# A change to a kernel

A Trainium2 kernel in Tile for eight cores. Each change is traced through the code before it is run; then its result is given, and at the end why.

## The inputs

From the reference program:

~~~python
D_MODEL = 1024
BATCH = 1
SEQ = 256
DEPTH = 2
GLA_HEADS = 4
GLA_KEY = D_MODEL // 2
GLA_VAL = D_MODEL
GLA_DK = GLA_KEY // GLA_HEADS
GLA_DV = GLA_VAL // GLA_HEADS
GLA_GATE_RANK = 16
GLA_TAU = 16.0
GLA_CHUNK = 64
GLA_SPLITS = (GLA_KEY, GLA_KEY, GLA_VAL, GLA_VAL, GLA_GATE_RANK)
GLA_COLS = 2 * GLA_KEY + 2 * GLA_VAL + GLA_GATE_RANK
RWKV_DIM = D_MODEL // 2
RWKV_HEAD = 64
RWKV_HEADS = RWKV_DIM // RWKV_HEAD
RWKV_DECAY_RANK = 64
RWKV_A_RANK = 64
RWKV_G_RANK = 128
RWKV_SPLITS = (RWKV_DIM, RWKV_DECAY_RANK, RWKV_DIM, RWKV_DIM, RWKV_A_RANK, RWKV_G_RANK)
RWKV_COLS = 3 * RWKV_DIM + RWKV_DECAY_RANK + RWKV_A_RANK + RWKV_G_RANK
RWKV_LN_EPS = 64e-5
N_IN = GLA_COLS + RWKV_COLS + 2 * D_MODEL
FFN_DIM = ((8 * D_MODEL // 3 + 255) // 256) * 256
N_EXPERTS = 8
MOE_TOP_K = 2
MOE_FFN = 7 * D_MODEL // 2
N_DENSE = (DEPTH + 1) // 2
N_MOE = DEPTH // 2
NORM_EPS = 1e-6
kernel_name = 'hybrid_gla_rwkv7_moe_adaln'
~~~

The reference program's inputs, by name, type and shape, before any split over the cores:

~~~text
x: bfloat16 [1, 256, 1024]
c: bfloat16 [1, 1024]
w_ada: bfloat16 [2, 1024, 6144]
b_ada: bfloat16 [2, 6144]
ln1_g: bfloat16 [2, 1024]
ln2_g: bfloat16 [2, 1024]
w_in: bfloat16 [2, 1024, 6928]
gla_alpha_up: bfloat16 [2, 16, 512]
gla_alpha_b: bfloat16 [2, 512]
gla_norm_g: bfloat16 [2, 1024]
gla_w_o: bfloat16 [2, 1024, 1024]
rwkv_mu: bfloat16 [2, 1792]
rwkv_w0: bfloat16 [2, 512]
rwkv_w2: bfloat16 [2, 64, 512]
rwkv_a0: bfloat16 [2, 512]
rwkv_a2: bfloat16 [2, 64, 512]
rwkv_g2: bfloat16 [2, 128, 512]
rwkv_k_k: bfloat16 [2, 512]
rwkv_k_a: bfloat16 [2, 512]
rwkv_r_k: bfloat16 [2, 8, 64]
rwkv_lnx_g: bfloat16 [2, 512]
rwkv_lnx_b: bfloat16 [2, 512]
rwkv_w_o: bfloat16 [2, 512, 1024]
w_out: bfloat16 [2, 1024, 1024]
ffn_w1: bfloat16 [1, 1024, 2816]
ffn_w3: bfloat16 [1, 1024, 2816]
ffn_w2: bfloat16 [1, 2816, 1024]
moe_router: bfloat16 [1, 1024, 8]
moe_w1: bfloat16 [1, 8, 1024, 3584]
moe_w3: bfloat16 [1, 8, 1024, 3584]
moe_w2: bfloat16 [1, 8, 3584, 1024]
lnf_g: bfloat16 [1024]
~~~

## The kernel

This version passes the check below. Parts that the changes do not touch are left out, as marked.

~~~python
import math
from concourse import mybir, bass
from concourse.masks import make_identity
from concourse.kernels.custom_comms import mesh
A = mybir.AluOpType
F = mybir.ActivationFunctionType
BF = mybir.dt.bfloat16
F32 = mybir.dt.float32
HF = mybir.dt.float16
X = mybir.AxisListType.X
G8 = [list(range(8))]
ALL = ("core_a", "core_b", "hbm")
KAP = 0.5 * math.exp(-0.5)
NM = 9
H0 = 16
def input_shard_spec():
    s = {}
    for n in ("ln1_g", "ln2_g", "gla_norm_g", "rwkv_w0", "rwkv_a0", "rwkv_k_k", "rwkv_k_a", "rwkv_lnx_g", "rwkv_lnx_b"):
        s[n] = (None, ALL)
    for n in ("rwkv_w2", "rwkv_a2", "rwkv_g2", "gla_w_o", "rwkv_w_o", "w_out", "ffn_w1", "ffn_w3", "ffn_w2"):
        s[n] = (None, None, ALL)
    s["x"] = (None, None, ALL)
# ... lines 23 to 30 left out
def kernel(tc, ins, outs):
    nc = tc.nc
    V, S, P, D, Q = nc.vector, nc.scalar, nc.gpsimd, nc.sync, nc.tensor
# ... lines 34 to 38 left out
    cst = tc.sbuf_pool(name="cst", bufs=1)
# ... lines 40 to 42 left out
    with cst as cst, wts as wts, act as act, psp as psp:
        cnt = [0]
        def ps(tag="ps"):
            cnt[0] += 1
            return psp.tile([128, 512], F32, name=f"ps{cnt[0]}", tag=tag, bufs=5 if tag == "ps" else 3)
        CLS = ((64, "s64", 14), (256, "s256", 2), (512, "s512", 8), (1024, "s1k", 10), (2048, "s2k", 5), (4160, "s4k", 4))
        MCLS = ((64, "m64", 4), (256, "m256", 8), (512, "m512", 18), (1024, "m1k", 15), (1040, "mlam", 2))
        GCLS = ((256, "g256", 4), (512, "g512", 12), (1024, "g1k", 14))
        mix = [None]
        def at(shape, dt, name, bufs=1, cls=CLS):
            n = math.prod(shape[1:]) * (4 if dt == F32 else 2)
            cnt[0] += 1
            for lim, tag, b in cls:
                if n <= lim:
                    return (act if cls is CLS else mix[0]).tile(shape, dt, name=f"{name}_{cnt[0]}", tag=tag, bufs=b)
        def mt(shape, dt, name):
            return at(shape, dt, name, cls=MCLS)
        def gt(shape, dt, name):
            return at(shape, dt, name, cls=GCLS)
        with tc.manual_schedule(engines={mybir.EngineType.Activation, mybir.EngineType.PE, mybir.EngineType.Pool}):
            ident = cst.tile([128, 128], BF, name="ident")
            make_identity(nc, ident[:])
            mhalf = cst.tile([128, 2], F32, name="mhalf")
            V.memset(mhalf[:], -0.5)
            ones_f = cst.tile([128, 64], F32, name="ones_f")
            V.memset(ones_f[:], 1.0)
            identf = cst.tile([128, 128], F32, name="identf")
            V.tensor_copy(identf[:], ident[:])
            ones_b = cst.tile([128, 128], BF, name="ones_b")
            V.memset(ones_b[:], 1.0)
            zb = cst.tile([128, 128], BF, name="zb")
            V.memset(zb[:], 0.0)
            k8 = cst.tile([8, 128], BF, name="k8")
            V.memset(k8[:], 1.0 / 1024.0)
            c64 = cst.tile([64, 64], BF, name="c64")
            V.memset(c64[:], 1.0 / 64.0)
            cen = cst.tile([64, 64], BF, name="cen")
            V.tensor_tensor(out=cen[:], in0=ident[:64, :64], in1=c64[:], op=A.subtract)
            mstr = cst.tile([128, 2, 128], F32, name="mstr")
            minc = cst.tile([128, 2, 128], F32, name="minc")
            mlow = cst.tile([128, 2, 128], F32, name="mlow")
            ustr = cst.tile([128, 128], BF, name="ustr")
            smask = cst.tile([128, 256], F32, name="smask")
            eps6 = cst.tile([128, 1], F32, name="eps6")
            eps5 = cst.tile([128, 1], F32, name="eps5")
            epsl = cst.tile([128, 1], F32, name="epsl")
            iota = cst.tile([128, 256], F32, name="iota")
            pr = cst.tile([8, 8], F32, name="pr")
            prb = cst.tile([8, 8], F32, name="prb")
            sel8 = cst.tile([8, 128], BF, name="sel8")
            ones8 = cst.tile([8, 128], F32, name="ones8")
            oh = cst.tile([8, 1], F32, name="oh")
# ... lines 95 to 115 left out
            def after(x, y, sync=True):
                c = mybir.DependencyClass.Sync if sync else mybir.DependencyClass.NoSync
                tc.add_manual_dep(x.ins, y.ins.name, mybir.DependencyInfo(c, mybir.DependencyReason.DATA), reason="order")
            xtok = act.tile([128, 2, 128], BF, name="xtok")
            vrs = [cst.tile([128, 128], BF, name=f"vr{i}") for i in range(4)]
# ... lines 121 to 125 left out
            def vload(g, name, src, n, w=128, c0=0, new=True, eng=None):
                if new:
                    row[name] = (g, nrow[g])
                    nrow[g] += n
                r = row[name][1]
                (eng or P).dma_start(out=vrs[g][r:r + n, c0:c0 + w], in_=src)
            def bada(g, l, q, eng):
                vload(g, f"bada{l}", ins["b_ada"][l].rearrange("(s c) -> s c", s=6)[:, bass.ds(q * 128, 128)], 6, eng=eng)
# ... lines 134 to 138 left out
            MU = [("rk", [(0, True, 64), (576, True, 64)]), ("vw", [(1088, True, 64), (512, False, 64)]), ("ad", [(1600, False, 64)]),
                  ("gd", [(1664, False, 128)])]
            for nm, parts in MU:
                c0 = 0
                for i, (o, dyn, w) in enumerate(parts):
                    sl = bass.ds(ppid * 64 + o, w) if dyn else slice(o, o + w)
                    vload(1, "mu" + nm, ins["rwkv_mu"][:, sl], 2, w, c0, i == 0)
                    c0 += w
            for nm in ("k_k", "w0", "a0"):
                vload(1, nm, ins["rwkv_" + nm][:, :], 2, 64)
            def late_q():
                def add(name, src, w):
                    row[name] = (3, nrow[3])
                    nrow[3] += 2
                    r = row[name][1]
                    queue.append(lambda: (vrs[3][r:r + 2, 0:w], src))
                for nm in ("k_a", "lnx_g", "lnx_b"):
                    add(nm, ins["rwkv_" + nm][:, :], 64)
                add("r_k", ins["rwkv_r_k"][:, 0, :], 64)
                add("alb", ins["gla_alpha_b"][:, :], 128)
                add("gng", ins["gla_norm_g"][:, :], 128)
                add("ln2", ins["ln2_g"][:, :], 128)
            row["bada1"], row["lnf"] = (2, 0), (2, 6)
            nrow[2] = 7
            rtb = cst.tile([128, 8], BF, name="rtb")
            queue = []
            issued = []
            def pump(n, gate=None, depth=4):
                for _ in range(min(n, len(queue))):
                    dst, src = queue.pop(0)()
                    i = D.dma_start(out=dst, in_=src)
                    if issued:
                        after(i, issued[-1], False)
                    if gate is not None:
                        after(i, gate)
                        gate = None
                    if len(issued) >= depth and dst.free_size() > 128:
                        after(i, issued[-depth])
                    issued.append(i)
            wada = [None, None]
            ada_r = {}
            def ada_q(ss):
                def mk(s_):
                    def f():
                        if wada[0] is None:
                            wada[0] = wts.tile([128, 8, 2, 128], BF, name="wada0", tag="moe", bufs=NM)
                        return wada[0][:, :, s_, :], ins["w_ada"][0].rearrange("(k p) c -> p k c", p=128)[:, :, bass.ds(spid * 128 + s_ * 1024, 128)]
                    return f
                queue.extend(mk(s_) for s_ in ss)
            def ada_block_q(l, i, base, n):
                def mk(h):
                    def f():
                        if (l, i) not in ada_r:
                            ada_r[l, i] = wts.tile([128, 8, 128 * n], BF, name=f"wadr{l}{i}", tag="moe", bufs=NM)
                        return ada_r[l, i][:, 4 * h:4 * h + 4, :], ins["w_ada"][l].rearrange("(k p) c -> p k c", p=128)[:, 4 * h:4 * h + 4, bass.ds(spid * 128 * (4 if l == 0 else 6) + base, 128 * n)]
                    return f
                queue.extend([mk(0), mk(1)])
            def small_q():
                queue.append(lambda: (vrs[2][0:6, :], ins["b_ada"][1].rearrange("(s c) -> s c", s=6)[:, bass.ds(spid * 128, 128)]))
                queue.append(lambda: (vrs[2][6:7, :], ins["lnf_g"][:].unsqueeze(0)))
                queue.append(lambda: (rtb[:], ins["moe_router"][0]))
            win = [None, None]
            WCOL = {"k": (64, 3088 + 576, 64, 64), "r": (0, 3088, 64, 64), "wd": (192, 3088 + 512, 0, 64), "v": (128, 3088 + 1088, 64, 64),
# ... lines 202 to 204 left out
            WA = ("k", "r", "wd", "v", "ad", "pa", "gd")
            WB = ("ga", "gb", "pg", "vg", "kg", "q")
            def win_q(l, names):
                def mk(nm, h):
                    def f():
                        if win[l] is None:
                            win[l] = wts.tile([128, 8, 1280], BF, name=f"win{l}", tag="win")
                        d0, s0, mul, w = WCOL[nm]
                        sl = slice(s0, s0 + w) if mul == 0 else bass.ds((spid // 2) * 128 + s0, w) if mul < 0 else bass.ds(spid * mul + s0, w)
                        ks = slice(0, 8) if h is None else slice(4 * h, 4 * h + 4)
                        return win[l][:, ks, d0:d0 + w], ins["w_in"][l].rearrange("(k p) c -> p k c", p=128)[:, ks, sl]
                    return f
                for nm in names:
                    queue.extend([mk(nm, 0), mk(nm, 1)] if l == 1 and WCOL[nm][3] == 128 else [mk(nm, None)])
            lw = [{}, {}]
            LW = {"w2": ([64, 64], lambda l: ins["rwkv_w2"][l]), "a2": ([64, 64], lambda l: ins["rwkv_a2"][l]),
# ... lines 221 to 224 left out
            def lw_q(l, names):
                def mk(nm):
                    def f():
                        shp, src = LW[nm]
                        lw[l][nm] = wts.tile(shp, BF, name=f"{nm}{l}", tag=nm, bufs=1 if nm in ("wo", "rwo", "wout") else 2)
                        return lw[l][nm][:], src(l)
                    return f
                queue.extend(mk(nm) for nm in names)
            MT = [(0, 128), (128, 128), (256, 96)]
            fw = {}
            def ffn_q():
                def one(nm):
                    def f(h):
                        def g():
                            if nm not in fw:
                                fw[nm] = wts.tile([128, 8, 352], BF, name="f" + nm, tag="moe", bufs=NM)
                            return fw[nm][:, 4 * h:4 * h + 4, :], ins["ffn_" + nm][0].rearrange("(k p) c -> p k c", p=128)[:, 4 * h:4 * h + 4, :]
                        return g
                    return [f(0), f(1)]
                def two(j, m0, M):
                    def f():
                        if "w2" not in fw:
                            fw["w2"] = wts.tile([128, 3, 8, 128], BF, name="fw2", tag="moe", bufs=NM)
                        return fw["w2"][:M, j, :, :], ins["ffn_w2"][0].rearrange("(r q) c -> q r c", r=8)[m0:m0 + M]
                    return f
# ... lines 250 to 252 left out
            MSUB = 4
            def moe_src(n, fc, i):
                k0, kn = i * 8 // MSUB, 8 // MSUB
                if n == "w2":
                    src = ins["moe_w2"][0, 0][fc * 512:(fc + 1) * 512, :].rearrange("(f p) c -> p f c", p=128)
                    return slice(k0 // 2, (k0 + kn) // 2), src[:, k0 // 2:(k0 + kn) // 2, :]
                return slice(k0, k0 + kn), ins["moe_" + n][0, 0].rearrange("(k p) c -> p k c", p=128)[:, k0:k0 + kn, fc * 512:(fc + 1) * 512]
            def moe_tile(n, fc):
                shp = [128, 4, 1024] if n == "w2" else [128, 8, 512]
                nmox[0] += 1
                if NM < nmox[0] <= NM + 5:
                    return mox[0].tile(shp, BF, name=f"m{n}{fc}", tag="mox", bufs=5)
                return wts.tile(shp, BF, name=f"m{n}{fc}", tag="moe", bufs=NM)
            def moe_q(fc):
                def mk(n, i):
                    def f():
                        if (n, fc) not in mw:
                            if fc == 2 and n != "w1":
                                t = wts.tile([128, 2, 8, 512], BF, name="mwin", tag="win")
                                mw["w3", fc], mw["w2", fc] = t[:, 0, :, :], t[:, 1, :, :].rearrange("p k c -> p (k c)").rearrange("p (f c) -> p f c", f=4)
                            else:
                                mw[n, fc] = moe_tile(n, fc)[:]
                        sl, src = moe_src(n, fc, i)
                        return mw[n, fc][:, sl, :], src
                    return f
# ... lines 278 to 284 left out
            FREE = len(queue)
# ... lines 286 to 307 left out
            def columns(g):
                n = nrow[g]
                pv = ps()
                Q.matmul(pv[:, 0:n], lhsT=vrs[g][:n, :], rhs=ident[:n, :n], start=True, stop=True)
                vec = cst.tile([128, n], F32, name=f"vec{g}")
                V.tensor_copy(vec[:], pv[:, 0:n])
                hlf = cst.tile([128, n], F32, name=f"hlf{g}")
                V.tensor_scalar(out=hlf[:], in0=vec[:], scalar1=0.5, scalar2=None, op0=A.mult)
                t = {"vec": vec, "hlf": hlf}
                if g & 1:
                    t["omv"] = cst.tile([128, n], F32, name=f"omv{g}")
                    V.tensor_scalar(out=t["omv"][:], in0=vec[:], scalar1=-1.0, scalar2=1.0, op0=A.mult, op1=A.add)
                    t["omh"] = cst.tile([128, n], F32, name=f"omh{g}")
                    V.tensor_scalar(out=t["omh"][:], in0=vec[:], scalar1=-0.5, scalar2=1.0, op0=A.mult, op1=A.add)
                tabs[g] = t
            def vc(name, l=0, n=128, t="vec", a=0):
                g, r = row[name]
                return tabs[g][t][a:n, r + l:r + l + 1]
# ... lines 326 to 331 left out
            rkb = [cst.tile([64, 64], HF, name=f"rkb{l}") for l in range(2)]
            cth = cst.tile([128, 8], F32, name="cth")
            S.activation(out=cth[:], in_=tabs[0]["vec"][:, 0:8], func=F.Tanh, scale=0.5)
            cact = cst.tile([128, 8], HF, name="cact")
            V.scalar_tensor_tensor(out=cact[:], in0=cth[:], scalar=1.0, in1=tabs[0]["hlf"][:, 0:8], op0=A.add, op1=A.mult)
            mod = cst.tile([128, 2, 6], F32, name="mod")
            def adaln_first():
                for s_ in (1, 0):
                    pm = ps()
                    for k in range(8):
                        Q.matmul(pm[:, 0:1], lhsT=wada[0][:, k, s_, :], rhs=cact[:, k:k + 1], start=k == 0, stop=k == 7)
                    V.tensor_scalar(out=mod[:, 0, s_:s_ + 1], in0=pm[:, 0:1], scalar1=vc("bada0", s_), scalar2=None, op0=A.add)
            def adaln_rest(l):
                nb, s0 = (4, 2) if l == 0 else (6, 0)
                pm = ps()
                for i in range(nb):
                    t, o = (ada_r[0, 0], i) if l == 0 else (ada_r[1, i // 3], i % 3)
                    for k in range(8):
                        Q.matmul(pm[:, i:i + 1], lhsT=t[:, k, o * 128:(o + 1) * 128], rhs=cact[:, k:k + 1], start=k == 0, stop=k == 7)
                mo = cst.tile([128, nb], F32, name=f"mo{l}")
                V.tensor_copy(mo[:], pm[:, 0:nb])
                moA = cst.tile([128, 8, nb], F32, name=f"moA{l}")
                allgather(moA[:], mo[:], "R p f -> S p R f")
                g, r = row[f"bada{l}"]
                mv = moA[:].rearrange("p r s -> p (r s)").rearrange("p (s b) -> p s b", b=8)[:, :, bass.ds(vpid, 1)].rearrange("p s o -> p (s o)")
                V.tensor_tensor(out=mod[:, l, s0:6], in0=mv, in1=tabs[g]["vec"][:, r + s0:r + 6], op=A.add)
            gp = cst.tile([128, 4], F32, name="gp")
            gh = cst.tile([128, 4], F32, name="gh")
            def gains(l, i):
                s_, nm = ((1, "ln1"), (4, "ln2"))[i]
                V.scalar_tensor_tensor(out=gp[:, 2 * l + i:2 * l + i + 1], in0=mod[:, l, s_:s_ + 1], scalar=1.0, in1=vc(nm, l), op0=A.add, op1=A.mult)
            def gate_half(l):
                V.tensor_scalar(out=gh[:, 2 * l:2 * l + 1], in0=mod[:, l, 2:3], scalar1=0.5, scalar2=None, op0=A.mult)
            LN_SET, EXP_SET = "natural_log_exp_and_others", "exp_and_others"
            def allgather(dst, src, pat, sizes=None, stream=None):
                mesh.tile_mesh_allgather_device(tc, dst, src, pat, sizes, replica_groups=G8, stream=stream)
            NW = 19
            def rstd(xT, nm, nw=NW):
                sq = at([128, 256], BF, "sq", 2)
                S.activation(out=sq[:], in_=xT[:], func=F.Square)
                S.preload_act_table_set(LN_SET)
                p1 = ps()
                Q.matmul(p1[0:1, 0:256], lhsT=ones_b[:, 0:1], rhs=sq[:], start=True, stop=True)
                ss = at([1, 256], BF, "ss", 2)
                V.tensor_copy(ss[:], p1[0:1, 0:256])
                ss8 = at([8, 256], BF, "ss8", 2)
                allgather(ss8[:], ss[:], "R p f -> S (R p) f")
                warm(6)
                p2 = ps()
                Q.matmul(p2[:, 0:256], lhsT=k8[:], rhs=ss8[:], start=True, stop=True)
                warm(nw)
                lg = at([128, 256], F32, "lnms", 2)
                S.activation(out=lg[:], in_=p2[:, 0:256], func=F.Ln, bias=eps6[:, 0:1])
                rs = at([128, 256], F32, "rs", 2)
                S.activation(out=rs[:], in_=lg[:], func=F.Exp, scale=-0.5)
                return rs
            hT = [act.tile([128, 8, 272], HF, name="hT")] * 2
            for h in hT[:1]:
                V.memset(h[:, :, H0 - 1:H0], 0.0)
            def normed(l, which, nw=NW):
                i = 2 * l + which
                rs = rstd(xT_cur[0], f"{l}{which}", nw)
                xg = at([128, 256], F32, "xg", 2)
                P.tensor_scalar(out=xg[:], in0=xT_cur[0][:], scalar1=gp[:, i:i + 1], scalar2=None, op0=A.mult)
                xs = at([128, 256], F32, "xs", 2)
                V.tensor_tensor(out=xs[:], in0=xg[:], in1=rs[:], op=A.mult)
                hm = at([128, 256], HF, "hm", 2)
                sh = mod[:, l, 3 * which:3 * which + 1]
                V.tensor_scalar(out=hm[:], in0=xs[:], scalar1=sh, scalar2=None, op0=A.add)
                return xs, hm, sh
            xT_cur = [xT]
            wz = cst.tile([128, 256], BF, name="wz")
            V.memset(wz[:], 0.0)
            def warm(n):
                p = ps()
                for _ in range(n):
                    Q.matmul(p[:, 0:256], lhsT=ident[:], rhs=wz[:], start=True, stop=True)
            ts = lambda j: slice(j * 128, (j + 1) * 128)
            def halves(t):
                return t.rearrange("p (j t) -> p j t", j=2)
            def chunks(t):
                return t.rearrange("p (c t) -> p c t", t=64)
            def mixer(l):
                w, d = win[l], lw[l]
                _, hm, _ = normed(l, 0)
                h = hT[0]
                allgather(h[:, :, H0:H0 + 256], hm[:], "R p f -> S p R f")
                S.preload_act_table_set(EXP_SET)
                if l == 0:
                    late_consts()
                def proj(c0, M):
                    p = ps()
                    first = None
                    for k in range(8):
                        i = Q.matmul(p[:M, 0:257], lhsT=w[:, k, c0:c0 + M], rhs=h[:, k, H0 - 1:H0 + 256], start=k == 0, stop=k == 7)
                        first = first or i
                    return p, first
                def gproj(p, a_, c0):
                    for k in range(8):
                        i = Q.matmul(p[:, a_ * 256:a_ * 256 + 256], lhsT=w[:, k, c0:c0 + 128], rhs=h[:, k, H0:H0 + 256], start=k == 0, stop=k == 7)
                    return i
                def shift_tmp(p, nm, M):
                    t = mt([128, 256], F32, "shtmp")
                    S.activation(out=t[:M], in_=p[:M, 1:257], func=F.Identity, scale=vc("mu" + nm, l, M, "omv"))
                    return t
                def shifted(o, p, t, nm, a, b):
                    V.scalar_tensor_tensor(out=o, in0=p[a:b, 0:256], scalar=vc("mu" + nm, l, b, "vec", a), in1=t[a:b, :], op0=A.mult, op1=A.add)
                p_rk, first = proj(0, 128)
                pump(N0 if l == 0 else N3, first)
                if l == 0:
                    columns(1)
                t = shift_tmp(p_rk, "rk", 128)
                kT = mt([64, 256], F32, "kT")
                shifted(kT[:], p_rk, t, "rk", 64, 128)
                sqk = mt([64, 256], BF, "sqk")
                S.activation(out=sqk[:], in_=kT[:], func=F.Square, scale=vc("k_k", l, 64))
                rT = mt([64, 256], F32, "rT")
                p_vw, _ = proj(128, 128)
                t2 = shift_tmp(p_vw, "vw", 128)
                vw = mt([128, 256], HF, "vw")
                shifted(vw[:], p_vw, t2, "vw", 0, 128)
                vb = vw[0:64, :]
                twd = mt([64, 256], HF, "twd")
                S.activation(out=twd[:], in_=vw[64:128, :], func=F.Tanh)
                if l == 0:
                    columns(3)
                    for i in range(2):
                        V.tensor_scalar(out=rkb[i][:], in0=ones_b[:64, :64], scalar1=vc("r_k", i, 64), scalar2=None, op0=A.mult)
                p_ad, _ = proj(384, 80)
                t3 = shift_tmp(p_ad, "ad", 64)
                p_gab = ps("pg")
                gproj(p_gab, 0, 1024)
                warm(3)
                pss = ps()
                for j in range(2):
                    Q.matmul(pss[:, j:j + 1], lhsT=sqk[:, ts(j)], rhs=ones_b[:64, 0:1], start=True, stop=True)
                ssm = mt([128, 2], F32, "ssm")
                V.tensor_scalar(out=ssm[:], in0=pss[:, 0:2], scalar1=1e-24, scalar2=None, op0=A.max)
                inv = mt([128, 2], F32, "inv")
                P.tensor_tensor(out=inv[:], in0=ssm[:], in1=mhalf[:], op=A.pow)
                dgi = mt([128, 2, 128], F32, "dgi")
                pz = ps()
                Q.matmul(pz[:64, 0:256], lhsT=d["w2"][:], rhs=twd[:], start=True, stop=True)
                thw = mt([64, 256], F32, "thw")
                S.activation(out=thw[:], in_=pz[:64, 0:256], func=F.Tanh, scale=0.5, bias=vc("w0", l, 64, "hlf"))
                d1 = mt([64, 256], F32, "d1")
                V.tensor_scalar(out=d1[:], in0=thw[:], scalar1=1.0, scalar2=None, op0=A.add)
                cl = mt([64, 256], F32, "cl")
                V.tensor_tensor_scan(out=cl[:], data0=smask[:64, :], data1=d1[:], initial=0.0, op0=A.mult, op1=A.add)
                adb = mt([64, 256], HF, "adb")
                shifted(adb[:], p_ad, t3, "ad", 0, 64)
                p_gd, _ = proj(256, 128)
                pza = ps()
                Q.matmul(pza[:64, 0:256], lhsT=d["a2"][:], rhs=adb[:], start=True, stop=True)
                tha = mt([64, 256], F32, "tha")
                S.activation(out=tha[:], in_=pza[:64, 0:256], func=F.Tanh, scale=0.5, bias=vc("a0", l, 64, "hlf"))
                pab = gt([16, 256], HF, "pab")
                S.activation(out=pab[:], in_=p_ad[64:80, 1:257], func=F.Copy)
                LamX = mt([64, 4, 65], F32, "LamX")
                V.memset(LamX[:, :, 0:1], 1.0)
                Lam, Lamp = LamX[:, :, 1:65], LamX[:, :, 0:64]
                S.activation(out=Lam, in_=chunks(cl[:]), func=F.Exp, scale=-KAP)
                iLam = mt([64, 256], F32, "iLam")
                S.activation(out=iLam[:], in_=cl[:], func=F.Exp, scale=KAP)
                V.tensor_tensor(out=dgi[:], in0=identf[:].unsqueeze(1).to_broadcast([128, 2, 128]),
                                in1=inv[:].unsqueeze(2).to_broadcast([128, 2, 128]), op=A.mult)
                gproj(p_gab, 1, 1152)
                pin = ps()
                for j in range(2):
                    Q.matmul(pin[:64, ts(j)], lhsT=ones_f[:], rhs=dgi[:, j, :], start=True, stop=True)
                t4 = shift_tmp(p_gd, "gd", 128)
                kkn = mt([64, 256], F32, "kkn")
                V.scalar_tensor_tensor(out=kkn[:], in0=kT[:], scalar=vc("k_k", l, 64), in1=pin[:64, 0:256], op0=A.mult, op1=A.mult)
                AR = mt([64, 2, 2, 128], BF, "AR")
                def seg(ap):
                    return ap.rearrange("p (j c) t -> p j c t", j=2)
                def arv(a_):
                    return AR[:, :, a_, :].rearrange("p j (c t) -> p j c t", c=2)
                V.scalar_tensor_tensor(out=arv(0), in0=seg(chunks(kkn[:])), scalar=-1.0, in1=seg(Lamp), op0=A.mult, op1=A.mult)
                av = mt([64, 256], F32, "av")
                P.tensor_scalar(out=av[:], in0=tha[:], scalar1=0.5, scalar2=0.5, op0=A.mult, op1=A.add)
                ai = mt([64, 256], F32, "ai")
                P.tensor_tensor(out=ai[:], in0=av[:], in1=iLam[:], op=A.mult)
                bh = mt([64, 256], BF, "bh")
                V.tensor_tensor(out=bh[:], in0=kkn[:], in1=ai[:], op=A.mult)
                kf = mt([64, 256], F32, "kf")
                P.tensor_scalar(out=kf[:], in0=tha[:], scalar1=vc("k_a", l, 64, "hlf"), scalar2=vc("k_a", l, 64, "omh"), op0=A.mult, op1=A.add)
                kp = mt([64, 256], F32, "kp")
                P.tensor_tensor(out=kp[:], in0=kT[:], in1=kf[:], op=A.mult)
                kh = mt([64, 256], BF, "kh")
                pz2 = ps("pg")
                Q.matmul(pz2[:, 0:256], lhsT=d["aup"][:], rhs=pab[:], start=True, stop=True)
                azb = gt([128, 256], F32, "azb")
                S.activation(out=azb[:], in_=pz2[:, 0:256], func=F.Abs, bias=vc("alb", l))
                p_g = ps("pg")
                gproj(p_g, 0, 896)
                pA = ps()
                for j in range(2):
                    Q.matmul(pA[:, j * 128:(j + 1) * 128], lhsT=bh[:, ts(j)], rhs=AR[:, j, 0, :], start=True, stop=True)
                for j in range(2):
                    Q.matmul(pA[:, 256 + j * 128:384 + j * 128], lhsT=AR[:, j, 0, :], rhs=bh[:, ts(j)], start=True, stop=True)
                Y = mt([128, 2, 128], HF, "Y")
# ... lines 534 to 558 left out
                G = {}
                def g1():
                    V.scalar_tensor_tensor(out=sil[:], in0=thp[:], scalar=1.0, in1=p_g[:, 0:256], op0=A.add, op1=A.mult)
                    lz = gt([128, 256], F32, "lz")
                    S.activation(out=lz[:], in_=ez[:], func=F.Ln, bias=1.0)
                    la = gt([128, 256], F32, "la")
                    P.tensor_tensor(out=la[:], in0=mnz[:], in1=lz[:], op=A.subtract)
                    bc = gt([128, 256], F32, "bc")
                    V.tensor_tensor_scan(out=bc[:], data0=smask[:], data1=la[:], initial=0.0, op0=A.mult, op1=A.add)
                    G["bc"] = bc
                def g2():
# ... lines 570 to 575 left out
                    kd = gt([128, 256], BF, "kd")
                    ebl = chunks(eb[:])[:, :, 63:64].to_broadcast([128, 4, 64])
                    P.tensor_tensor(out=chunks(kd[:]), in0=chunks(ke[:]), in1=ebl, op=A.mult)
                    qe = gt([128, 256], BF, "qe")
# ... lines 580 to 595 left out
                def g4(n):
# ... lines 597 to 604 left out
                    if n == 0:
                        V.tensor_copy(gn[:], pkv)
                    else:
                        V.scalar_tensor_tensor(out=gn[:], in0=G["gS"][:], scalar=G["eb"][:, n * 64 + 63:n * 64 + 64], in1=pkv, op0=A.mult, op1=A.add)
                    G["gS"] = gn
# ... lines 610 to 612 left out
                def g5():
                    sqo = gt([128, 256], BF, "sqo")
                    pO = ps("pg")
                    for j in range(2):
                        Q.matmul(pO[:, ts(j)], lhsT=G["vk"][:, j, :], rhs=G["att"][:, j, :], start=True, stop=False)
                        for hf_ in range(2):
                            n = 2 * j + hf_
                            if n:
                                Q.matmul(pO[:, n * 64:n * 64 + 64], lhsT=G[n][:], rhs=G["qe"][:, n * 64:n * 64 + 64], start=False, stop=hf_ == 1)
                    G["pO"], G["sqo"] = pO, sqo
                def g5b():
                    pO, sqo = G["pO"], G["sqo"]
                    S.activation(out=sqo[:], in_=pO[:, 0:256], func=F.Square)
                    po1 = ps("pg")
                    Q.matmul(po1[0:1, 0:256], lhsT=ones_b[:, 0:1], rhs=sqo[:], start=True, stop=True)
                    sso = gt([1, 256], BF, "sso")
                    V.tensor_copy(sso[:], po1[0:1, 0:256])
                    sso8 = gt([8, 256], BF, "sso8")
                    allgather(sso8[:], sso[:], "R p f -> S (R p) f")
                    og = gt([128, 256], F32, "og")
                    V.scalar_tensor_tensor(out=og[:], in0=pO[:, 0:256], scalar=vc("gng", l, 128, "hlf"), in1=sil[:], op0=A.mult, op1=A.mult)
                    G.update(og=og, sso8=sso8)
                def g6():
# ... lines 636 to 644 left out
                    uaA = at([128, 8, 256], HF, "uaA")
                    allgather(uaA[:], ua[:], "R (q k) t -> S (R q) k t", {"q": 16})
                    G["uaA"] = uaA
                LamL = Lam[:, :, 63:64].to_broadcast([64, 4, 64])
                bbar = mt([64, 256], BF, "bbar")
                kbar = mt([64, 256], BF, "kbar")
                P.tensor_tensor(out=chunks(bbar[:]), in0=chunks(bh[:]), in1=LamL, op=A.mult)
                P.tensor_tensor(out=chunks(kbar[:]), in0=chunks(kh[:]), in1=LamL, op=A.mult)
                E = {}
                def e1():
                    pg_ = ps()
                    Q.matmul(pg_[:64, 0:256], lhsT=d["g2"][:], rhs=sg[:], start=True, stop=True)
                    E["gT"] = mt([64, 256], F32, "gT")
                    S.activation(out=E["gT"][:], in_=pg_[:64, 0:256], func=F.Copy)
                    pbk = ps()
                    for j in range(2):
                        Q.matmul(pbk[:, j * 128:j * 128 + 64], lhsT=bbar[:, ts(j)], rhs=ident[:64, :64], start=True, stop=True)
                        Q.matmul(pbk[:, j * 128 + 64:j * 128 + 128], lhsT=kbar[:, ts(j)], rhs=ident[:64, :64], start=True, stop=True)
                    BK = mt([128, 2, 2, 64], HF, "BK")
                    S.activation(out=BK[:].rearrange("p j a t -> p (j a t)"), in_=pbk[:, 0:256], func=F.Copy)
                    E["BK"] = BK
                def e2():
                    pA2 = ps()
                    for j in range(2):
                        Q.matmul(pA2[:, ts(j)], lhsT=bh[:, ts(j)], rhs=AR[:, j, 1, :], start=True, stop=True)
                        Q.matmul(pA2[:, 256 + j * 128:384 + j * 128], lhsT=kh[:, ts(j)], rhs=AR[:, j, 1, :], start=True, stop=True)
                    E["RbT"] = mt([128, 2, 128], HF, "RbT")
                    V.tensor_tensor(out=E["RbT"][:], in0=halves(pA2[:, 0:256]), in1=minc[:], op=A.mult)
                    E["RkT"] = mt([128, 2, 128], HF, "RkT")
                    V.tensor_tensor(out=E["RkT"][:], in0=halves(pA2[:, 256:512]), in1=minc[:], op=A.mult)
                def e3():
                    pbn = ps()
                    Q.matmul(pbn[:64, 0:256], lhsT=rkb[l][:], rhs=rkk[:], start=True, stop=True)
                    bon = mt([64, 256], F32, "bon")
                    V.tensor_tensor(out=bon[:], in0=pbn[:64, 0:256], in1=vb, op=A.mult)
                    E["bl"] = mt([64, 256], F32, "bl")
                    P.tensor_scalar(out=E["bl"][:], in0=bon[:], scalar1=vc("lnx_b", l, 64), scalar2=None, op0=A.add)
                def e0():
                    V.tensor_tensor(out=AkT[:], in0=halves(pK[:, 0:256]), in1=mstr[:], op=A.mult)
                    pR = ps()
                    for j in range(2):
                        Q.matmul(pR[:, j * 128:j * 128 + 64], lhsT=AR[:, j, 0, :], rhs=ident[:64, :64], start=True, stop=True)
                        Q.matmul(pR[:, j * 128 + 64:j * 128 + 128], lhsT=AkT[:, j, :], rhs=Vc[:, j, :], start=True, stop=True)
                    R = mt([128, 256], HF, "R")
                    S.activation(out=R[:], in_=pR[:, 0:256], func=F.Copy)
                    E["R"] = R
                def e6():
                    S.activation(out=thg[:], in_=gdT[:], func=F.Tanh, scale=0.5)
                    S.activation(out=thp[:], in_=p_g[:, 0:256], func=F.Tanh, scale=0.5)
                    S.preload_act_table_set(LN_SET)
                    P.tensor_scalar(out=sg[:], in0=thg[:], scalar1=0.5, scalar2=0.5, op0=A.mult, op1=A.add)
                def e7():
                    S.activation(out=vgT[:], in_=p_g[:, 256:512], func=F.Copy)
                    if l == 0:
                        pump(N0W)
                rkk = mt([64, 256], HF, "rkk")
                def e5():
                    shifted(rT[:], p_rk, t, "rk", 0, 64)
                    V.tensor_tensor(out=arv(1), in0=seg(chunks(rT[:])), in1=seg(Lam), op=A.mult)
                    P.tensor_tensor(out=rkk[:], in0=rT[:], in1=kp[:], op=A.mult)
                YX = [(Y, Xm)]
# ... lines 706 to 719 left out
                def apply(i):
                    pr_ = ps()
                    for j in range(2):
                        Q.matmul(pr_[:, ts(j)], lhsT=YX[i][0][:, j, :], rhs=E["R"][:, ts(j)], start=True, stop=True)
                    Rn = mt([128, 256], HF, "R")
                    V.tensor_tensor(out=Rn[:], in0=pr_[:, 0:256], in1=E["R"][:], op=A.add)
                    E["R"] = Rn
# ... lines 727 to 763 left out
                R = E["R"]
# ... lines 765 to 776 left out
                    if n:
                        Q.matmul(pH[n % 2][:64, j * 128 + 64:j * 128 + 128], lhsT=Rv[sl, j, 0, :], rhs=BK[sl, j, 0, :], start=True, stop=True)
                Sb = [None] * 4
                Sb[1] = mt([64, 64], HF, "Sb")
                S.activation(out=Sb[1][:], in_=pH[0][:64, 0:64], func=F.Copy)
                Gm = mt([64, 2, 64], HF, "Gm")
                Hs = mt([64, 2, 64], F32, "Hs")
                for n in (1, 2):
                    o = 128 * (n // 2)
                    V.scalar_tensor_tensor(out=Gm[:, n - 1, :], in0=identf[:64, :64], scalar=Lam[:, n, 63:64],
                                           in1=pH[n % 2][:64, o + 64:o + 128], op0=A.mult, op1=A.add)
                    S.activation(out=Hs[:, n - 1, :], in_=pH[n % 2][:64, o:o + 64], func=F.Copy)
                e3()
                for n in range(3):
                    g4(n)
                Qm = mt([64, 2, 128], HF, "Qm")
                V.tensor_tensor(out=Qm[:], in0=halves(pQ[:64, 0:256]), in1=AR[:, :, 1, :], op=A.add)
                for n in range(1, 3):
                    pS = ps()
                    Q.matmul(pS[:64, 0:64], lhsT=Gm[:, n - 1, :], rhs=Sb[n][:], start=True, stop=True)
                    Sb[n + 1] = mt([64, 64], HF, "Sb")
                    V.tensor_tensor(out=Sb[n + 1][:], in0=pS[:64, 0:64], in1=Hs[:, n - 1, :], op=A.add)
                sqy = mt([64, 256], BF, "sqy")
                pY = ps()
                for j in range(2):
                    Q.matmul(pY[:64, ts(j)], lhsT=Rv[:, j, 1, :], rhs=RbT[:, j, :], start=True, stop=False)
                    Q.matmul(pY[:64, ts(j)], lhsT=Vc[:, j, :], rhs=RkT[:, j, :], start=False, stop=False)
                    for hf_ in range(2):
                        n = 2 * j + hf_
                        if n:
                            Q.matmul(pY[:64, n * 64:n * 64 + 64], lhsT=Sb[n][:], rhs=Qm[:, j, hf_ * 64:hf_ * 64 + 64], start=False, stop=hf_ == 1)
                g5()
                g5b()
                S.activation(out=sqy[:], in_=pY[:64, 0:256], func=F.Square)
                pvr = ps()
                Q.matmul(pvr[:64, 0:256], lhsT=c64[:], rhs=sqy[:], start=True, stop=True)
                lnv = mt([64, 256], F32, "lnv")
                S.activation(out=lnv[:], in_=pvr[:64, 0:256], func=F.Ln, bias=epsl[:64, 0:1])
                rsd = mt([64, 256], F32, "rsd")
                S.activation(out=rsd[:], in_=lnv[:], func=F.Exp, scale=-0.5)
                y1 = mt([64, 256], F32, "y1")
                V.scalar_tensor_tensor(out=y1[:], in0=pY[:64, 0:256], scalar=vc("lnx_g", l, 64), in1=rsd[:], op0=A.mult, op1=A.mult)
                y2 = mt([64, 256], F32, "y2")
                V.tensor_tensor(out=y2[:], in0=y1[:], in1=E["bl"][:], op=A.add)
                ub = mt([64, 256], HF, "ub")
                V.tensor_tensor(out=ub[:], in0=y2[:], in1=E["gT"][:], op=A.mult)
                ubA = at([128, 4, 256], HF, "ubA")
                allgather(ubA[:], ub[:], "R (q k) t -> S (R q) k t", {"q": 16}, "b")
                g6()
                uaA = G["uaA"]
                pump(N1 if l == 0 else 2 * MSUB, None, 2)
                pyb = ps()
                for k in range(4):
                    Q.matmul(pyb[:, 0:256], lhsT=d["rwo"][:, k, :], rhs=ubA[:, k, :], start=k == 0, stop=k == 3)
                mb = mt([128, 256], F32, "mb")
                V.scalar_tensor_tensor(out=mb[:], in0=tgb[:], scalar=1.0, in1=pyb[:, 0:256], op0=A.add, op1=A.mult)
                warm(13)
                pya = ps()
                for k in range(8):
                    Q.matmul(pya[:, 0:256], lhsT=d["wo"][:, k, :], rhs=uaA[:, k, :], start=k == 0, stop=k == 7)
                ma = mt([128, 256], F32, "ma")
                V.scalar_tensor_tensor(out=ma[:], in0=tga[:], scalar=1.0, in1=pya[:, 0:256], op0=A.add, op1=A.mult)
                mg = mt([128, 256], HF, "mg")
                V.tensor_tensor(out=mg[:], in0=ma[:], in1=mb[:], op=A.add)
                mgA = at([128, 8, 256], HF, "mgA")
                allgather(mgA[:], mg[:], "R (q k) t -> S (R q) k t", {"q": 16})
                warm(24)
                pxo = ps()
                for k in range(8):
                    Q.matmul(pxo[:, 0:256], lhsT=d["wout"][:, k, :], rhs=mgA[:, k, :], start=k == 0, stop=k == 7)
                xn = at([128, 256], F32, "xT", 2)
                V.scalar_tensor_tensor(out=xn[:], in0=pxo[:, 0:256], scalar=gh[:, 2 * l:2 * l + 1], in1=xT_cur[0][:], op0=A.mult, op1=A.add)
                xT_cur[0] = xn
            rtf = cst.tile([128, 8], F32, name="rtf")
            shb = cst.tile([128, 128], F32, name="shb")
            shA = cst.tile([128, 8], F32, name="shA")
            shr = cst.tile([128, 8], F32, name="shr")
            def ffn(l):
                _, hm, _ = normed(l, 1)
                h = hT[1]
                allgather(h[:, :, H0:H0 + 256], hm[:], "R p f -> S p R f")
                S.preload_act_table_set(EXP_SET)
                acs = []
                first = None
                for j, (m0, M) in enumerate(MT):
                    p1, p3 = ps(), ps()
                    for pp, nm in ((p1, "w1"), (p3, "w3")):
                        for k in range(8):
                            i = Q.matmul(pp[:M, 0:256], lhsT=fw[nm][:, k, m0:m0 + M], rhs=h[:, k, H0:H0 + 256], start=k == 0, stop=k == 7)
                            first = first or i
                    if j == 0:
                        pump(N2, None, 2)
                    th = at([128, 256], F32, "fth", 2)
                    S.activation(out=th[:M], in_=p1[:M, 0:256], func=F.Tanh, scale=0.5)
                    u = at([128, 256], F32, "fu", 2)
                    V.scalar_tensor_tensor(out=u[:M], in0=th[:M], scalar=1.0, in1=p1[:M, 0:256], op0=A.add, op1=A.mult)
                    a = at([128, 256], HF, "fa", 3)
                    V.scalar_tensor_tensor(out=a[:M], in0=p3[:M, 0:256], scalar=0.5, in1=u[:M], op0=A.mult, op1=A.mult)
                    aA = at([128, 8, 256], HF, f"faA{j}")
                    allgather(aA[:M], a[:M], "R p f -> S p R f", None, "b" if j == 1 else None)
                    acs.append(aA)
                columns(2)
                adaln_rest(1)
                V.tensor_copy(rtf[:], rtb[:])
                V.tensor_scalar(out=shb[:], in0=mod[:, 1, 3:4].to_broadcast([128, 128]), scalar1=1.0, scalar2=None, op0=A.mult)
                allgather(shA[:].unsqueeze(2), shb[:, 0:1], "R p f -> S p R f", None, "b")
                gains(1, 0)
                gains(1, 1)
                gate_half(1)
                psr = ps()
                Q.matmul(psr[:, 0:8], lhsT=shb[:], rhs=rtf[:], start=True, stop=True)
                V.tensor_copy(shr[:], psr[:, 0:8])
                pump(N4, None, 2)
                warm(8)
                p = ps()
                for j, (m0, M) in enumerate(MT):
                    for k in range(8):
                        Q.matmul(p[:, 0:256], lhsT=fw["w2"][:M, j, k, :], rhs=acs[j][:M, k, :], start=j == 0 and k == 0, stop=j == 2 and k == 7)
                xn = at([128, 256], F32, "xT", 2)
                V.scalar_tensor_tensor(out=xn[:], in0=p[:, 0:256], scalar=mod[:, l, 5:6], in1=xT_cur[0][:], op0=A.mult, op1=A.add)
                xT_cur[0] = xn
            W = 256
            def moe(l):
                i3 = 2 * l + 1
                sq = at([128, 256], BF, "sq", 2)
                S.activation(out=sq[:], in_=xT_cur[0][:], func=F.Square)
                S.preload_act_table_set(LN_SET)
                xg = at([128, 256], F32, "xg", 2)
                V.tensor_scalar(out=xg[:], in0=xT_cur[0][:], scalar1=gp[:, i3:i3 + 1], scalar2=None, op0=A.mult)
                hm = at([128, 256], HF, "hm", 2)
                V.tensor_copy(hm[:], xg[:])
                pl = ps()
                for t in range(2):
                    Q.matmul(pl[:, 16 + t:17 + t], lhsT=sq[:, t * 128:(t + 1) * 128], rhs=ones_b[:, 0:1], start=True, stop=True)
                for t in range(2):
                    Q.matmul(pl[:, t * 8:(t + 1) * 8], lhsT=xg[:, t * 128:(t + 1) * 128], rhs=rtf[:], start=True, stop=True)
                lgp = at([128, 26], F32, "lgp")
                V.tensor_copy(lgp[:, 18:26], shr[:])
                V.tensor_copy(lgp[:, 0:18], pl[:, 0:18])
                lgA = at([128, 8, 26], F32, "lgA")
                allgather(lgA[:], lgp[:], "R p f -> S p R f")
                pt = ps()
                for t in range(2):
                    Q.matmul(pt[:, t * 128:(t + 1) * 128], lhsT=hm[:, t * 128:(t + 1) * 128], rhs=ident[:], start=True, stop=True)
                hk = at([128, 2, 128], HF, "hk")
                V.tensor_copy(hk[:].rearrange("p t d -> p (t d)"), pt[:, 0:256])
                hkA = at([128, 8, 256], HF, "hkA")
                allgather(hkA[:], hk[:].rearrange("p t d -> p (t d)"), "R p f -> S p R f", None, "b")
                pb = [ps() for _ in range(4)]
                def clear(b_):
                    S.activation(out=halves(b_[:]), in_=wz[:].unsqueeze(1).to_broadcast([128, 2, 256]), func=F.Copy)
                clear(pb[0])
                clear(pb[1])
                warm(8)
                lgr = at([128, 26], F32, "lgr")
                V.tensor_reduce(out=lgr[:], in_=lgA[:].rearrange("p r e -> p e r"), axis=X, op=A.add)
                lnm = at([128, 2], F32, "lnm")
                S.activation(out=lnm[:], in_=lgr[:, 16:18], func=F.Ln, scale=1.0 / 1024.0, bias=eps6[:, 0:1])
                rst = at([128, 2], F32, "rst")
                S.activation(out=rst[:], in_=lnm[:], func=F.Exp, scale=-0.5)
                lg = at([128, 16], F32, "lg")
                mx = at([128, 2, 8], F32, "mx")
                for t in range(2):
                    V.scalar_tensor_tensor(out=lg[:, t * 8:(t + 1) * 8], in0=lgr[:, t * 8:(t + 1) * 8], scalar=rst[:, t:t + 1], in1=lgr[:, 18:26], op0=A.mult, op1=A.add)
                    V.max(out=mx[:, t, :], in_=lg[:, t * 8:(t + 1) * 8])
                le = at([128, 2], F32, "le")
                V.tensor_copy(le[:], lg[:].rearrange("p (t e) -> p t e", t=2)[:, :, bass.ds(vpid, 1)].rearrange("p t o -> p (t o)"))
                m1 = mx[:, :, 0:1].rearrange("p t o -> p (t o)")
                m2 = mx[:, :, 1:2].rearrange("p t o -> p (t o)")
                dd = at([128, 2, 2], F32, "dd")
                V.tensor_tensor(out=dd[:, 0, :], in0=m2, in1=m1, op=A.subtract)
                V.tensor_tensor(out=dd[:, 1, :], in0=le[:], in1=m1, op=A.subtract)
                sel = at([128, 2], F32, "sel")
                V.tensor_tensor(out=sel[:], in0=le[:], in1=m2, op=A.is_ge)
                selb = at([128, 2], BF, "selb")
                V.tensor_copy(selb[:], sel[:])
                pp0, pp1 = ps("pg"), ps("pg")
                Q.matmul(pp0[:, 0:1], lhsT=ustr[:], rhs=selb[:, 0:1], start=True, stop=True)
                Q.matmul(pp1[:, 0:1], lhsT=ones_b[:], rhs=selb[:, 0:1], start=True, stop=False)
                Q.matmul(pp1[:, 0:1], lhsT=ustr[:], rhs=selb[:, 1:2], start=False, stop=True)
                pos = at([128, 2], F32, "pos")
                V.tensor_copy(pos[:, 0:1], pp0[:, 0:1])
                V.tensor_copy(pos[:, 1:2], pp1[:, 0:1])
                pc = ps("pg")
                for t in range(2):
# ... lines 962 to 983 left out
                PW = at([128, 2, 256], BF, "PW")
# ... lines 985 to 987 left out
                for q4 in range(4):
# ... lines 989 to 993 left out
                    for kk in range(2):
                        k = q4 * 2 + kk
                        if kk == 0:
                            S.activation(out=heT[:, k, :], in_=pg[:, kk * W:(kk + 1) * W], func=F.Identity, bias=shA[:, k:k + 1])
                        else:
                            V.tensor_scalar(out=heT[:, k, :], in0=pg[:, kk * W:(kk + 1) * W], scalar1=shA[:, k:k + 1], scalar2=None, op0=A.add)
                pump(len(queue), i)
                ppt = ps("pg")
# ... lines 1002 to 1004 left out
                PT = at([128, 2, 256], BF, "PT")
# ... lines 1006 to 1010 left out
                def down(prev):
                    fc, acs, wt2 = prev
                    order = [(ft, m) for ft in range(4) for m in range(8)] if fc < 6 else [(ft, m) for m in range(8) for ft in range(4)]
                    for ft, m in order:
                        Q.matmul(py[m // 2][:, (m % 2) * W:(m % 2) * W + W].shape_from_register(sreg), lhsT=wt2[:, ft, m * 128:(m + 1) * 128],
                                 rhs=acs[ft // 2][:, ft % 2, :].shape_from_register(sreg), start=fc == 0 and ft == 0 and m % 2 == 0, stop=fc == 6 and ft == 3 and m % 2 == 1)
# ... lines 1017 to 1041 left out
                for q4 in range(4):
                    dst = yT[:, 2 * q4:2 * q4 + 2, :].rearrange("p m s -> p (m s)")
                    if q4 % 2 == 0:
                        S.activation(out=dst, in_=py[q4][:], func=F.Copy)
                    else:
                        V.tensor_copy(dst, py[q4][:])
                for q4 in range(4):
# ... lines 1049 to 1053 left out
                    if q4 % 2 == 0:
                        S.activation(out=dst, in_=src, func=F.Copy)
                    else:
                        V.tensor_copy(dst, src)
                for q2 in range(4):
# ... lines 1059 to 1064 left out
                    if q2 % 2 == 0:
                        V.tensor_copy(dst, po[:])
                    else:
                        S.activation(out=dst, in_=po[:], func=F.Copy)
                got = at([128, 8, 256], HF, "got")
# ... lines 1070 to 1073 left out
                xn = at([128, 256], F32, "xT", 2)
                V.scalar_tensor_tensor(out=xn[:], in0=px[:, 0:256], scalar=mod[:, l, 5:6], in1=xT_cur[0][:], op0=A.mult, op1=A.add)
                xT_cur[0] = xn
            mixpool = tc.sbuf_pool(name="mix", bufs=1)
# ... lines 1078 to 1103 left out
            ykA = at([128, 8, 130], F32, "ykA")
            allgather(ykA[:], yk[:], "R p f -> S p R f")
            sfs = at([128, 2], F32, "sfs")
            V.tensor_reduce(out=sfs[:], in_=ykA[:, :, 128:130].rearrange("p r t -> p t r"), axis=X, op=A.add)
# ... lines 1108 to 1111 left out
            for t in range(2):
# ... lines 1113 to 1115 left out
                if t == 0:
                    V.tensor_scalar(out=dst, in0=src, scalar1=rf[:, t:t + 1], scalar2=None, op0=A.mult)
                else:
                    S.activation(out=dst[:, 0:4, :], in_=src[:, 0:4, :], func=F.Copy, scale=rf[:, t:t + 1])
                    V.tensor_scalar(out=dst[:, 4:8, :], in0=src[:, 4:8, :], scalar1=rf[:, t:t + 1], scalar2=None, op0=A.mult)
                (D if t == 0 else S).dma_start(out=out[0, t * 128:(t + 1) * 128, :], in_=ob[:])
~~~

## The check

Each version is built for the chip and then run in the instruction-level simulator with its race detector on. The run must end, and the outputs must be finite and agree with the reference within bounds. A version can fail by a data race, a semaphore race, a deadlock, NaN or inf, wrong values, a read of memory that it has not written, or a refusal by the build. The simulator fills memory that was never written with NaN and refuses most reads of bytes that still belong to an earlier tile. Tile gives a tile its slot at its first write; tiles of one tag take their slots in the order in which the code first writes them, while other ready work may be reordered; a deadlock over slots is found when the kernel is built. The race detector takes semaphore waits and drains, with what follows from them, as order. Queue order serves between TensorE's matmuls and transposes, except in the row-tile case below; on another engine it does not order a compute instruction's write after an earlier compute instruction's read, whatever the distance. It also counts as data races, when nothing orders them, two engines on one PSUM bank and 32-partition quadrant, reads included; two matmuls from different row tiles of one tiling mode into one bank and quadrant; and two Pool instructions in which different Q7 cores both read or both write the same 16 partitions, the cores being counted from each operand's start partition. A wait on an engine's compute instruction covers its earlier compute instructions. Most reads of SBUF or PSUM bytes last written under another tensor's name are refused, padding included.

## Change 1, to the kernel above

~~~diff
--- before.py
+++ after.py
@@ -411,6 +411,17 @@
                 return t.rearrange("p (j t) -> p j t", j=2)
             def chunks(t):
                 return t.rearrange("p (c t) -> p c t", t=64)
+            rtf = cst.tile([128, 8], F32, name="rtf")
+            shb = cst.tile([128, 128], F32, name="shb")
+            shA = cst.tile([128, 8], F32, name="shA")
+            shr = cst.tile([128, 8], F32, name="shr")
+            def shift_terms():
+                V.tensor_copy(rtf[:], rtb[:])
+                V.tensor_scalar(out=shb[:], in0=mod[:, 1, 3:4].to_broadcast([128, 128]), scalar1=1.0, scalar2=None, op0=A.mult)
+                allgather(shA[:].unsqueeze(2), shb[:, 0:1], "R p f -> S p R f")
+                psr = ps()
+                Q.matmul(psr[:, 0:8], lhsT=shb[:], rhs=rtf[:], start=True, stop=True)
+                V.tensor_copy(shr[:], psr[:, 0:8])
             def mixer(l):
                 w, d = win[l], lw[l]
                 _, hm, _ = normed(l, 0)
@@ -455,6 +466,8 @@
                 S.activation(out=twd[:], in_=vw[64:128, :], func=F.Tanh)
                 if l == 0:
                     columns(3)
+                else:
+                    shift_terms()
                     for i in range(2):
                         V.tensor_scalar(out=rkb[i][:], in0=ones_b[:64, :64], scalar1=vc("r_k", i, 64), scalar2=None, op0=A.mult)
                 p_ad, _ = proj(384, 80)
@@ -847,10 +860,6 @@
                 xn = at([128, 256], F32, "xT", 2)
                 V.scalar_tensor_tensor(out=xn[:], in0=pxo[:, 0:256], scalar=gh[:, 2 * l:2 * l + 1], in1=xT_cur[0][:], op0=A.mult, op1=A.add)
                 xT_cur[0] = xn
-            rtf = cst.tile([128, 8], F32, name="rtf")
-            shb = cst.tile([128, 128], F32, name="shb")
-            shA = cst.tile([128, 8], F32, name="shA")
-            shr = cst.tile([128, 8], F32, name="shr")
             def ffn(l):
                 _, hm, _ = normed(l, 1)
                 h = hT[1]
@@ -877,15 +886,9 @@
                     acs.append(aA)
                 columns(2)
                 adaln_rest(1)
-                V.tensor_copy(rtf[:], rtb[:])
-                V.tensor_scalar(out=shb[:], in0=mod[:, 1, 3:4].to_broadcast([128, 128]), scalar1=1.0, scalar2=None, op0=A.mult)
-                allgather(shA[:].unsqueeze(2), shb[:, 0:1], "R p f -> S p R f", None, "b")
                 gains(1, 0)
                 gains(1, 1)
                 gate_half(1)
-                psr = ps()
-                Q.matmul(psr[:, 0:8], lhsT=shb[:], rhs=rtf[:], start=True, stop=True)
-                V.tensor_copy(shr[:], psr[:, 0:8])
                 pump(N4, None, 2)
                 warm(8)
                 p = ps()
~~~

### Trace

1. Hunks, in order.
   - Hunk 1 declares `rtf`, `shb`, `shA`, `shr` (pool `cst`) before `mixer` and adds `shift_terms()`: two VectorE writes, one allgather on the default stream into `shA`, one matmul into a `ps()` tile, one copy into `shr`.
   - Hunk 2, in `mixer`, adds `else: shift_terms()` after `columns(3)`. The loop over `rkb[i]` keeps its indentation and so now stands under the `else`.
   - Hunk 3 removes the four declarations before `ffn`.
   - Hunk 4 removes the same work from `ffn`, where the allgather named stream "b".

2. Hunk 1, shapes and space. `rtf` is 32 bytes per partition, `shb` 512, `shA` 32, `shr` 32, all in `cst` before and after, so no space is added. The matmul takes fp32 operands, lhsT 128x128 and rhs 128x8, and writes 8 fp32 columns of one bank, as the removed one did. Legality is unchanged.

3. Hunk 1, producers. Are `mod[:, 1, 3:4]` and `rtb` written before `shift_terms()` runs? `adaln_rest(1)` writes `mod[:, l, s0:6]` with `s0` = 0 for l = 1, in `ffn`. `rtb[:]` is the destination of a `small_q` entry drained by `pump`. The driver lines that call mixer and ffn are left out. `mixer(1)` itself needs `win[1]`, `mod[:, 1, 0:2]` through `normed(1, 0)`, and the gains that `ffn` makes, so it must follow `ffn(0)`. The producers of `mod` therefore precede. `rtb` was already read inside `ffn`, at an earlier point in code order, so it is queued by then.

4. Hunk 1, consumers. `rtf`, `shr` and `shA` are read only in the printed `moe(l)`: `rhs=rtf[:]`, `lgp[:, 18:26]` from `shr`, and `bias=shA[:, k:k + 1]`. Layer 1's moe follows mixer(1). Those reads are met by the new writes.

5. Hunk 2, PSUM. Can the extra `ps()` tile block? On the layer 1 trip the "ps" tag has 5 slots. `p_rk` is held until `e5` reads it, `p_vw` is read by `shift_tmp` and `shifted` before this point, and `psr` is the next tile. Its matmul waits only for `shb` and `rtf`, two VectorE writes earlier in code, and its copy to `shr` does not wait for the allgather. The slot frees with that copy. No cycle shows in the printed lines.

6. Hunk 2, stream. Moving from "b" to the default stream puts the gather after `allgather(h[:, :, H0:H0 + 256], hm[:], ...)` of the same mixer and ahead of the later `sso8` one. All cores issue it in the same order, as the code is the same on each. Nothing here reads `shA` early.

7. Hunk 2, the loop. Which trip now runs `V.tensor_scalar(out=rkb[i][:], in0=ones_b[:64, :64], scalar1=vc("r_k", i, 64), ...)`? Before, l = 0 ran `columns(3)` and then wrote `rkb[0]` and `rkb[1]`. Now:
   - l = 0: only `columns(3)` runs; nothing writes either tile.
   - l = 1: `shift_terms()`, then i = 0 writes `rkb[0]` and i = 1 writes `rkb[1]`.

8. Who reads `rkb`? `e3()` holds `Q.matmul(pbn[:64, 0:256], lhsT=rkb[l][:], rhs=rkk[:], ...)`, and mixer calls `e3()` unconditionally after the `Hs` loop. On l = 0 that reads `rkb[0]`, 64 partitions of 64 fp16 values. The tiles are created by `rkb = [cst.tile([64, 64], HF, name=f"rkb{l}") for l in range(2)]`, with no write there. Could another line fill them? The printed code has no other write to `rkb`. `late_consts` is partly left out, but the passing version wrote these tiles from the table of `columns(3)`, which does not exist when `late_consts` runs, so it cannot hold the right values in time.

9. Consequence. The first read of `rkb[0]` precedes, in code order, its first write, which belongs to layer 1. A tile gets its slot at its first write, so this read names bytes that were never written under that tile. In the simulator the bytes are NaN; `pbn`, `bon`, `E["bl"]`, `y2`, `ub` and every core's gather depend on them.

10. Hunks 3 and 4. The removed `psr` and gather leave `columns(2)`, `adaln_rest(1)` and the `gains` in place. The removed gather was the only reader of `shb[:, 0:1]` there, and no other line in `ffn` used those four tiles. The stream "b" uses for `aA` at j = 1 and `ubA` remain.

11. Weighing. The moved shift terms are sound on the printed lines. The swallowed loop is certain on every schedule: layer 0's `e3` reads `rkb[0]` before anything writes it. The expected first report is that unwritten read.

Verdict before the run: it reads memory that it has not written, or goes out of bounds (chance of passing: 3 in 100).

### Result

The version read memory that it had not written, or went out of bounds.

~~~text
concourse.bass_interp.WorkerFailure: Worker process crashed during simulation: 1 (exit code 1), 2 (exit code 1), 3 (exit code 1), 4 (exit code 1), 5 (exit code 1), 6 (exit code 1), 7 (exit code 1), 8 (exit code 1)
Worker 1 raised RuntimeError: Attempt to read data for sbuf tensor rkb0_217 (id: 44) accessed memory that's uninitialized
(The other workers' errors are in this exception's `raised`, and on stderr.)
~~~

## Trying a fix

Steps 7 to 9 found this fault: `rkb0_217` (id 44) is the tile `rkb[0]`, which `e3()` reads at l = 0 while the swallowed loop writes it only at l = 1. The repair must return that loop to the `if l == 0:` arm and leave `shift_terms()` alone under `else:`.

~~~diff
--- before.py
+++ after.py
@@ -467,8 +467,8 @@
                 if l == 0:
                     columns(3)
+                    for i in range(2):
+                        V.tensor_scalar(out=rkb[i][:], in0=ones_b[:64, :64], scalar1=vc("r_k", i, 64), scalar2=None, op0=A.mult)
                 else:
                     shift_terms()
-                    for i in range(2):
-                        V.tensor_scalar(out=rkb[i][:], in0=ones_b[:64, :64], scalar1=vc("r_k", i, 64), scalar2=None, op0=A.mult)
                 p_ad, _ = proj(384, 80)
                 t3 = shift_tmp(p_ad, "ad", 64)
~~~

Layer 0 again writes both `rkb` tiles from the table of `columns(3)` before either `e3()` reads one. Layer 1 runs only the moved shift terms, whose inputs `mod` and `rtb` come from earlier work. The first failure may have hidden a fault in the gather's new place on the default stream, or in the extra `ps()` tile. Since `psr` is freed by a copy that does not wait for that gather, both risks look small. Chance of passing: 88 in 100.

The patched version passed the check.

The pass confirms that the loop back under `if l == 0:` cures the fault, and that the shift terms hold at their new place and on the default stream in the simulator; the patched version was not run on a chip. Nothing of the change is given up and no order is added. The forecast's claim that `mod` and `rtb` come from earlier work rests partly on left-out driver and queue lines.

## Why change 1 failed

The rule is the stated check's: most reads of memory that was never written are refused. Before the change, the layer 0 mixer wrote both `rkb` tiles right after `columns(3)`, so each was filled before the `e3()` of its own layer. The message does not name the reading instruction; the printed matmul in `e3()` is the likely one.

A chip would be harmed too (not run): by the code, layer 0's bonus term `pbn` would be formed from whatever bytes lay in that slot, not from `r_k`.

The trace in hindsight. The forecast was right. Steps 7 to 9 decided it.

Step 10 is false in "The removed gather was the only reader of `shb[:, 0:1]` there": the removed matmul with `lhsT=shb[:]` read that column as well, so there were two readers. Step 4 is false in saying that `rtf` is read only in `moe(l)`: the matmul in `shift_terms()` reads it too, as `rhs=rtf[:]`, after the copy that writes it. Step 8 is false in calling `late_consts` partly left out: only its call is printed, and no line of its definition. Step 5 is false in saying that the matmul into `psr` waits only for `shb` and `rtf`: it is the first write of `psr`, so it also waits for one of the five "ps" slots to be free of its earlier tile.

Step 3 inferred the order of the layers from what `mixer(1)` needs, as the driver lines are left out. Step 8 set aside `late_consts` by argument; the result settles that nothing had written `rkb[0]` by the read. The patched version keeps `shift_terms()` at this place and on the default stream and passed, which settles the conclusions of steps 5 and 6 for the simulator.

To carry over. When a change inserts an `else:` arm above statements that keep their indentation, check which arm owns the lines below it, and whether each tile they wrote still has a writer before its first read on every layer's trip.
